# A change to a kernel

A Trainium2 kernel in raw Bass. Each change is traced through the code before it is run; then its result is given, and at the end why.

## The inputs

From the reference program:

~~~python
D_MODEL = 2048
BATCH = 1
SEQ = 256
DEPTH = 1
CHUNK = 64
D_MIX = D_MODEL
N_GROUPS = 4
GROUP_W = D_MIX // N_GROUPS
HEAD_DIM = 64
A_HEADS = GROUP_W // HEAD_DIM
A_HEAD_DIM = HEAD_DIM
A_LORA_W = 64
A_LORA_A = 64
A_LORA_G = 128
A_GN_EPS = A_HEAD_DIM * 1e-5
B_HEADS = GROUP_W // HEAD_DIM
B_HEAD_DIM = HEAD_DIM
IDX_HEADS = 4
IDX_DIM = 64
TOPK_MAX = 256
Q_BLOCK = 128
C_HEADS = GROUP_W // HEAD_DIM
C_HEAD_DIM = HEAD_DIM
LEFT_CHUNKS = 8
REL_CLIP = 256
D_HEADS = GROUP_W // HEAD_DIM
D_KEY_DIM = HEAD_DIM // 2
D_VAL_DIM = HEAD_DIM
RET_GN_EPS = 1e-5
D_FF = 256 * ((8 * D_MODEL // 3 + 255) // 256)
CONV_W = 3
LN_EPS = 1e-5
DEEPNORM_ALPHA = (2 * DEPTH) ** 0.25
DEEPNORM_BETA = (8 * DEPTH) ** -0.25
A_SPLITS = (GROUP_W, GROUP_W, GROUP_W, A_LORA_W, A_LORA_A, A_LORA_G)
B_SPLITS = (GROUP_W, B_HEAD_DIM, B_HEAD_DIM, IDX_HEADS * IDX_DIM, IDX_DIM, IDX_HEADS)
C_SPLITS = (GROUP_W, GROUP_W, GROUP_W)
A_COLS = sum(A_SPLITS)
B_COLS = sum(B_SPLITS)
def setup_inputs(seed: int = 0) -> dict:
    key = jax.random.key(seed)
    ks = iter(jax.random.split(key, 32))
    nrm = lambda shape, scale: jax.random.normal(next(ks), shape, F32) * scale
    L = DEPTH
    return {
        'x': nrm((BATCH, SEQ, D_MODEL), 1.0),
        'c': nrm((BATCH, D_MODEL), 1.0),
        'w_mod': nrm((L, D_MODEL, 6 * D_MODEL), 0.2 * D_MODEL ** -0.5),
        'b_mod': nrm((L, 6 * D_MODEL), 0.01),
        'w_in': nrm((L, D_MODEL, N_IN), D_MODEL ** -0.5),
        'rwkv_mu': jax.random.uniform(next(ks), (L, A_COLS), F32),
        'rwkv_w0': jax.random.uniform(next(ks), (L, GROUP_W), F32, -6.0, 1.0),
        'rwkv_w2': nrm((L, A_LORA_W, GROUP_W), 0.1 * A_LORA_W ** -0.5),
        'rwkv_a0': nrm((L, GROUP_W), 0.1),
        'rwkv_a2': nrm((L, A_LORA_A, GROUP_W), 0.1 * A_LORA_A ** -0.5),
        'rwkv_g2': nrm((L, A_LORA_G, GROUP_W), A_LORA_G ** -0.5),
        'rwkv_kk': 0.85 + nrm((L, GROUP_W), 0.05),
        'rwkv_ka': 1.0 + nrm((L, GROUP_W), 0.05),
        'rwkv_rk': nrm((L, A_HEADS, A_HEAD_DIM), 0.1),
        'rwkv_ln_g': 1.0 + nrm((L, GROUP_W), 0.02),
        'rwkv_ln_b': nrm((L, GROUP_W), 0.02),
        'chunk_rel_bias': nrm((L, C_HEADS, 2 * REL_CLIP + 1), 0.1),
        'w_out': nrm((L, D_MIX, D_MODEL), DEEPNORM_BETA * D_MIX ** -0.5),
        'ln1_g': 1.0 + nrm((L, D_MODEL), 0.02),
        'ln1_b': nrm((L, D_MODEL), 0.02),
        'w_up': nrm((L, D_MODEL, 2 * D_FF), D_MODEL ** -0.5),
        'conv_w': nrm((L, CONV_W, D_FF), CONV_W ** -0.5),
        'conv_b': nrm((L, D_FF), 0.02),
        'w_down': nrm((L, D_FF, D_MODEL), DEEPNORM_BETA * D_FF ** -0.5),
        'ln2_g': 1.0 + nrm((L, D_MODEL), 0.02),
        'ln2_b': nrm((L, D_MODEL), 0.02),
    }
def setup_inputs(seed=0):
    import zlib
    import numpy as np
    out = dict(_drawn_inputs(seed))
    spreads = {}
    factors = {'b_mod': 3.5,
     'rwkv_w2': 8.0,
     'rwkv_a0': 8.0,
     'rwkv_a2': 8.0,
     'rwkv_kk': 8.0,
     'rwkv_ka': 7.767,
     'rwkv_ln_g': 25.128,
     'rwkv_ln_b': 26.469,
     'chunk_rel_bias': 41.836,
     'ln1_g': 2.714,
     'ln1_b': 2.771,
     'conv_b': 8.0,
     'ln2_g': 22.997,
     'ln2_b': 22.07}
    for name, (base, spread) in spreads.items():
        noise = np.random.default_rng([zlib.crc32(name.encode()), seed]).standard_normal(out[name].shape)
        drawn = base * np.exp(spread * noise) if base else spread * noise
        out[name] = jnp.asarray(drawn.astype(out[name].dtype))
    for name, factor in factors.items():
        out[name] = (out[name] * factor).astype(out[name].dtype)
    return out
~~~

## The kernel

This version passes the check below. Parts that the changes do not touch are left out, as marked.

~~~python
import concourse.bass as bass
from concourse import mybir
from contextlib import ExitStack
D, T, P = 2048, 256, 128
KT = D // P
CHUNK, HD = 64, 64
GW = 512
HEADS = GW // HD
D_FF = 256 * ((8 * D // 3 + 255) // 256)
FT = D_FF // P
A_COLS, B_COLS, C_COLS, D_COLS = 3 * GW + 256, GW + 2 * HD + 4 * 64 + 64 + 4, 3 * GW, 2 * 256 + 2 * GW
B0, C0, D0 = A_COLS, A_COLS + B_COLS, A_COLS + B_COLS + C_COLS
# ... lines 13 to 18 left out
RING = 4
AHEAD = 3
# ... lines 21 to 27 left out
MOD_W = 1024
# ... lines 29 to 46 left out
GROUPS = 4
GROUP_CHUNKS = 7
FIRST_CHUNKS = (GROUPS - 1) * GROUP_CHUNKS
MODS_BESIDE_H = 2
K_BLOCK, R_BLOCK, V_BLOCK, QI_BLOCK, LORA = 0, 1, 2, 3, "lora"
A_TILES = {K_BLOCK: 4, LORA: 12, R_BLOCK: 0, V_BLOCK: 8}
def chunk_at(n):
    g, i = divmod(n, GROUP_CHUNKS)
    if g < GROUPS:
        b = [K_BLOCK, K_BLOCK, LORA, R_BLOCK, R_BLOCK, V_BLOCK, V_BLOCK][i]
        return (b, 4 * g, 4) if b == LORA else (b, 4 * g + 2 * (i in (1, 4, 6)), 2)
    if n < 4 * CH_IN:
        return QI_BLOCK, 4 * (n - GROUPS * GROUP_CHUNKS), 4
    b, j = divmod(n, CH_IN)
# ... lines 61 to 86 left out
def mods_at(n, half):
    if n < RW_FROM:
        return int(n >= FIRST_CHUNKS and (half == 1 or n >= GROUPS * GROUP_CHUNKS))
# ... lines 90 to 94 left out
def mod_turns():
    turns, part, q = {}, 4, 4 * KT + MODS_BESIDE_H
    for k in range(2 * N_IN_BLOCKS * CH_IN):
        stage = (k - 2 * RW_FROM) % len(RW)
        free = k < 2 * (RW_FROM - 5) or (3 <= stage <= 12 if k < 2 * RW_TO else k < 2 * AT_FROM + 4)
        if part <= 7 and q >= (part + 1) * KT and free:
            turns[divmod(k, 2)] = part
            part += 1
        q += mods_at(*divmod(k, 2))
# ... lines 104 to 107 left out
def encoder_layer(nc, x, c, w_mod, b_mod, w_in, rwkv_mu, rwkv_w0, rwkv_w2, rwkv_a0, rwkv_a2, rwkv_g2,
# ... lines 109 to 114 left out
    def sb(name, shape, off_kb, dt=f32):
        return nc.alloc_sbuf_tensor_at(name, shape, dt, offset=base + int(off_kb * 1024))
# ... lines 117 to 121 left out
    LN2G, LN2B = sb("LN2G", [P, D], 48), sb("LN2B", [P, D], 56)
    GB2, DGM2, ZT2 = sb("GB2", [P, D], 64), sb("DGM2", [P, 4, 512], 168), sb("ZT2", [P, 512], 76)
    FHI = sb("FHI", [P, FT, T], 80, f32r)
    FLO = sb("FLO", [P, FT, T], 80 + FT, f32r)
    MODR = sb("MODR", [P, RING, MOD_W], 80)
    ACC = sb("ACC", [P, 2, MOD_W], 96)
    PA = sb("PA", [P, 14, T], 104)
    DQK, DV, DG = sb("DQK", [P, 4, T], 104), sb("DV", [P, 2, GW], 108), sb("DG", [P, 2, GW], 112)
    BQ, BK = sb("BQ", [P, 4, T], 118), sb("BK", [P, 2, T], 122)
    BQI, BVW = sb("BQI", [P, 2, T], 124), sb("BVW", [P, 2, 68], 126)
    CQ, CK, CV = sb("CQ", [P, 4, T], 127), sb("CK", [P, 4, T], 131), sb("CV", [P, 2, GW], 135)
    W2A2, G2 = sb("W2A2", [P, GW], 139), sb("G2", [P, GW], 141)
    LNAG, LNAB = sb("LNAG", [P, GW], 147), sb("LNAB", [P, GW], 173)
    AL = sb("AL", [P, UNITS, T], 143)
    EM, SIG = sb("EM", [P, 2, P], 149), sb("SIG", [P, UNITS, T], 168.25)
# ... lines 137 to 142 stand in the diff
    YSU, YSQ = sb("YSU", [P, 2, P], 175), sb("YSQ", [P, 2, GW], 168.25)
    MST = sb("MST", [P, HD], 172.5)
    TB, RK = sb("TB", [P, 2, 2, P], 180), sb("RK", [P, T], 182)
    RH, SA = sb("RH", [P, P], 183), sb("SA", [P, P], 183.5)
    AR, BH, KH = sb("AR", [P, 2, 2, P], 184), sb("BH", [P, T], 186), sb("KH", [P, T], 187)
    RN, SQ = sb("RN", [P, 4, T], 188), sb("SQ", [P, 4, T], 154.25)
    PB, PTB = sb("PB", [P, 2, 384], 147), sb("PTB", [P, 2, 384], 150)
    SC, RL, SEL = sb("SC", [P, 384], 153), sb("RL", [P, 2, T], 154.5), sb("SEL", [P, 384], 156.5, bf16)
    STD, BIA = sb("STD", [P, 2, 384], 157.25), sb("BIA", [P, HEADS, T], 160.25)
    X0, X1 = sb("X0", [P, 2, D], 176), sb("X1", [P, 2, D], 176)
    YG = [sb(f"Y{g}", [P, 2, GW], 176 + 4 * i) for i, g in enumerate("ABCD")]
    YA, YD = YG[0], YG[3]
    XT, HTMP = sb("XT", [P, KT, T], 120), sb("HTMP", [P, 4, T], 172)
    XR, GB1 = sb("XR", [P, 2, D], 104), sb("GB1", [P, D], 120)
# ... lines 157 to 161 left out
    SM = sb("SM", [P, 224], 199.875)
# ... lines 163 to 165 left out
    def cf(name, n=128):
        return CFT[:, CF[name]:CF[name] + n]
    def cb(name, n=128, i=0):
        return CBT[:, CB[name] + i * 128:CB[name] + i * 128 + n]
    def pc(name, i=0):
        return PCOL[:, PR[name] + i:PR[name] + i + 1]
    def bc(ap, shape):
        return ap.unsqueeze(len(shape) - 1).broadcast_to(shape)
    IDENT, ONES, HEADS2, FLIP = cf("ident"), cf("ones"), cf("heads2"), cf("flip")
    IDB = cb("ident")
    OMU, CC = SM[:, 0:14], SM[:, 16:32]
    KMID, NKMID, IMID = SM[:, 32:34], SM[:, 34:36], SM[:, 36:38]
    BON = SM[:, 40:56]
    NM, SUM, REC = SM[:, 56:72], SM[:, 72:104], SM[:, 104:120]
# ... lines 180 to 185 stand in the diff
        def sem(name):
            return ctx.enter_context(nc.semaphore(name))
        G = [ctx.enter_context(nc.psum_tensor(f"G{i}", [P, 512], f32)) for i in range(4)]
        M = [ctx.enter_context(nc.psum_tensor(f"M{i}", [P, 512], f32)) for i in range(4)]
        raw_in = [sem(f"raw_in{i}") for i in range(RING)]
        mod_in = [sem(f"mod_in{i}") for i in range(RING)]
        hi_done, lo_done = sem("hi_done"), sem("lo_done")
        w_used = sem("w_used")
        evac = [sem("evac_even"), sem("evac_odd")]
        mod_done, mod_sum, mod_col = sem("mod_done"), sem("mod_sum"), sem("mod_col")
        c_in, cf_in, x_in, prow_in = sem("c_in"), sem("cf_in"), sem("x_in"), sem("prow_in")
        late_in, lnp_in, ln2_in, bias_in = sem("late_in"), sem("lnp_in"), sem("ln2_in"), sem("bias_in")
        pcol_pe, pcol_done, silu_c = sem("pcol_pe"), sem("pcol_done"), sem("silu_c")
        xt_pe, xt_act = sem("xt_pe"), sem("xt_act")
        h_new, h_hi, h_lo = sem("h_new"), sem("h_hi"), sem("h_lo")
        mixed, gates = sem("mixed"), sem("gates")
        kn_sq, kn_pe, kn_sqrt = sem("kn_sq"), sem("kn_pe"), sem("kn_sqrt")
        rw_pe, rw_act, rw_dve = sem("rw_pe"), sem("rw_act"), sem("rw_dve")
        lora_pe, prep_dve, prep_act = sem("lora_pe"), sem("prep_dve"), sem("prep_act")
        lnab_in = sem("lnab_in")
        centred, squared, var_sum, std_done = sem("centred"), sem("squared"), sem("var_sum"), sem("std_done")
        a_gate, a_done = sem("a_gate"), sem("a_done")
        ix_pe, ix_act, ix_dve, sel_done = sem("ix_pe"), sem("ix_act"), sem("ix_dve"), sem("sel_done")
        at_s, at_max, at_exp, at_turn, at_pt, at_pv, at_y = (sem("at_" + n) for n in
                                                            ("s", "max", "exp", "turn", "pt", "pv", "y"))
        ret_s, ret_m, ret_pv, ret_y, d_done = (sem("ret_" + n) for n in ("s", "m", "pv", "y", "done"))
        y_pe, y_hi, y_lo = sem("y_pe"), sem("y_hi"), sem("y_lo")
        gb_dve, gb_pe, gb_act = sem("gb_dve"), sem("gb_pe"), sem("gb_act")
        ln_var, ln_std, zn_done, zn_pe = sem("ln_var"), sem("ln_std"), sem("zn_done"), sem("zn_pe")
        x1_done = sem("x1_done")
        conv_cp, g_pre, g_sig = sem("conv_cp"), sem("g_pre"), sem("g_sig")
# ... lines 217 to 222 stand in the diff
        EV0 = EV[-2:]
        EV1 = [EV0[0] + 4, EV0[1] + 4]
        EV2 = [EV1[0] + 4 * N_UP, EV1[1] + 2 * N_UP]
        def raw_count(n):
            double = sum(1 for m in range(n % RING, n + 1, RING) if m // CH_IN == 5)
            return 16 * (n // RING + 1 + double)
        RAW_SHIFT = raw_count(N0_OUT) - 16 * (N0_OUT // RING + 1)
        def pair(b):
            if b == V_BLOCK:
                return M[0], M[1]
            return (M[2],) if b == LORA else (G[2 * (b % 2)], G[2 * (b % 2) + 1])
        def out_pair(b):
            return G[2 * (b % 2)], G[2 * (b % 2) + 1]
        def wide(w, s):
# ... lines 237 to 245 left out
        def _(sp):
            sp.dma_start(CCOL, c.rearrange("a (p t) -> (a p) t", t=KT)).then_inc(c_in, 16)
            sp.dma_start(CFT[:, :], const_f).then_inc(cf_in, 16)
            xv = x.rearrange("a (t p) d -> (a p) t d", p=P)
            for t in range(2):
                sp.dma_start(X0[:, t, :], xv[:, t, :]).then_inc(x_in, 16)
# ... lines 252 to 272 left out
            for n in range(N0_OUT):
                b, kt, kts = chunk_at(n)
                if n == 0:
                    sp.wait_ge(mod_done, 10)
                if n == FIRST_CHUNKS + 3:
# ... lines 278 to 282 left out
                if n == FIRST_CHUNKS + 5:
# ... lines 284 to 293 left out
                if n == AT_FROM + AHEAD:
# ... lines 295 to 300 left out
            with sp.Fori(0, N_UP) as i:
                for j in range(2 * CH_IN):
                    half, jj = divmod(j, CH_IN)
# ... lines 304 to 324 left out
        def _(pool):
# ... lines 326 to 329 left out
            for q in range(4 * KT):
                m, t = divmod(q, KT)
                if q >= RING:
                    pool.wait_ge(mod_done, q - RING + 1)
                pool.dma_start(MODR[:, t % RING, :].rearrange("p (s n) -> p s n", s=2),
                               wm6[:, t, 0:2, m * 512:(m + 1) * 512]).then_inc(mod_in[t % RING], 16)
            def parts(first, last):
                with pool.Fori(first, last) as m:
                    for t in range(KT):
                        pool.wait_ge(mod_done, m * KT + (t - RING + 1))
                        pool.dma_start(MODR[:, t % RING, :], wm[:, t, ds(m * MOD_W, MOD_W)])\
                            .then_inc(mod_in[t % RING], 16)
            parts(4, MOD_PARTS - 2)
            pool.wait_ge(d_done, 1)
            pool.wait_ge(mod_done, MODS_IN)
# ... lines 345 to 350 left out
            def last_parts(i, ks):
                for k in ks:
                    pool.wait_ge(mod_done, i * 8 + (MODS_IN + k - RING + 1))
                    row, m = i * 4 + k // 2, MOD_PARTS - 2 + k % 2
                    pool.dma_start(MODR2[:, k % RING:k % RING + 1, :], wm[:, ds(row, 1), m * MOD_W:(m + 1) * MOD_W])\
                        .then_inc(mod_in[k % RING], 16)
# ... lines 357 to 363 left out
            for n, c0 in enumerate(range(0, D, 512)):
                for t in range(2):
                    pool.wait_ge(x1_done, 2 * n + t + 1)
                    pool.tensor_tensor(X1[:, t, c0:c0 + 512], X1[:, t, c0:c0 + 512], LN1B[:, c0:c0 + 512], ALU.add)\
# ... lines 368 to 371 left out
            for n in range(2):
                cols = slice(n * (D // 2), (n + 1) * (D // 2))
                pool.wait_ge(scaled, n + 1)
                pool.tensor_tensor(X1[:, 1, cols], X1[:, 1, cols], LN2B[:, cols], ALU.add).then_inc(out_ready[1], 1)
        @block.scalar
        def _(act):
            def split_hi(n):
                if n >= N_ALL:
                    return
                s = n % RING
                act.wait_ge(raw_in[s], raw_count(n))
                if n >= RING:
                    act.wait_ge(w_used, n - RING + 1)
                if n // CH_IN == 5:
                    for dst, src in dup_views(WHI, s):
                        ins = act.activation(dst, src, ACT.Copy)
                    ins.then_inc(hi_done, 1)
                else:
                    act.activation(WHI[:, s, :, :], RAW[:, s, :, :], ACT.Copy).then_inc(hi_done, 1)
            def split_hi_at(s, groups, n):
                act.wait_ge(raw_in[s], groups * 16 + (RAW_SHIFT + 16))
                act.wait_ge(w_used, n + (1 - RING))
                act.activation(WHI[:, s, :, :], RAW[:, s, :, :], ACT.Copy).then_inc(hi_done, 1)
            act.wait_ge(c_in, 16)
            act.activation(CSG, CCOL, ACT.Sigmoid).then_inc(silu_c, 1)
            for g, (dst, n) in enumerate([(PCOL[:, 0:122], 122), (PCOL[:, 128:248], 120), (BMC[:, :], 96)]):
                act.wait_ge(pcol_pe, g + 1)
                act.activation(dst, M[g][:, 0:n], ACT.Copy).then_inc(pcol_done, 1)
# ... lines 400 to 411 stand in the diff
                act.wait_ge(w_used, DONE_AT[b])
                banks = pair(b)
                if b in A_TILES:
                    for i in range(2 * len(banks)):
                        j = A_TILES[b] + i
                        act.activation(PA[:, j, :], banks[i // 2][:, (i % 2) * T:(i % 2) * T + T],
                                       ACT.Copy, scale=OMU[:, j:j + 1]).then_inc(mixed, 1)
                    return
                e = evac[b % 2]
                if b == QI_BLOCK:
                    act.activation(BQI[:, :, :], banks[0][:, :], ACT.Copy).then_inc(e, 1)
                elif b in (4, 6):
                    for i in range(2):
                        act.activation((BQ if b == 4 else CQ)[:, 2 * i:2 * i + 2, :], banks[i][:, :], ACT.Copy,
                                       scale=HD ** -0.5).then_inc(e, 1)
                elif b == 5:
                    act.activation(BK[:, :, :], banks[0][:, :], ACT.Copy).then_inc(e, 1)
                    act.activation(BVW[:, :, :], banks[1][:, 0:256].rearrange("p (t n) -> p t n", t=2)[:, :, 0:68],
                                   ACT.Copy).then_inc(e, 1)
                elif b == 7:
                    for i in range(2):
                        act.activation(CK[:, 2 * i:2 * i + 2, :], banks[i][:, :], ACT.Copy).then_inc(e, 1)
                elif b in (8, 10):
                    for i in range(2):
                        act.activation((CV if b == 8 else DV)[:, i, :], banks[i][:, :], ACT.Copy).then_inc(e, 1)
# ... lines 437 to 468 left out
            def rwkv(u, stage):
                def pe():
                    act.wait_ge(rw_pe, step(RW, stage, u))
                if stage == "turn":
                    pe()
                    act.activation(TB[:, :, :, :], M[2][:, :], ACT.Copy)
                    act.activation(VTA[:, :, u * P:(u + 1) * P], M[3][:, 0:256], ACT.Copy)
                    act.activation(BON.rearrange("p (c h) -> p c h", c=2)[:, :, 2 * u:2 * u + 2],
                                   M[3][:, 256:260], ACT.Copy).then_inc(rw_act, 1)
                elif stage == "rhs0":
                    pe()
                    act.activation(RH[:, :], M[2][:, 0:128], ACT.Copy).then_inc(rw_act, 1)
                elif stage == "sa0":
                    pe()
                    act.activation(SA[:, :], M[3][:, 0:128], ACT.Copy).then_inc(rw_act, 1)
                elif stage == "state":
                    pe()
                    act.activation(YA[:, 0, u * P:(u + 1) * P], M[0][:, 0:128], ACT.Copy).then_inc(rw_act, 1)
                elif stage == "rhs1":
                    pe()
                    act.activation(RH[:, 0:64], M[2][:, 0:64], ACT.Copy)
                    act.activation(RH[:, 64:128], M[3][:, 0:64], ACT.Copy).then_inc(rw_act, 1)
                    if u + 1 < UNITS:
                        decays(u + 1)
                elif stage == "sa1":
                    pe()
                    act.activation(SA[:, :], M[0][:, 0:128], ACT.Copy).then_inc(rw_act, 1)
                elif stage == "y1":
                    pe()
                    act.activation(YA[:, 1, u * P:u * P + 64], M[2][:, 0:64], ACT.Copy)
                    act.activation(YA[:, 1, u * P + 64:(u + 1) * P], M[3][:, 0:64], ACT.Copy).then_inc(rw_act, 1)
# ... lines 500 to 512 left out
            def attention(g, h):
# ... lines 514 to 523 left out
                if 1 <= h <= HEADS:
# ... lines 525 to 528 left out
                    act.activation(PTB[:, i % 2, :], M[2][:, 0:384], ACT.Copy).then_inc(at_pt, 1)
            def retention(a):
                if a == 4:
                    act.wait_ge(ret_pv, HEADS)
                    for t in range(2):
                        act.activation(YD[:, t, :], M[2 + t][:, :], ACT.Copy).then_inc(ret_y, 1)
# ... lines 535 to 538 left out
            for n in range(FIRST_CHUNKS, N0_OUT):
                for half in range(2):
# ... lines 541 to 543 left out
                    if half == 1:
                        split_hi(n + AHEAD)
# ... lines 546 to 554 left out
                    elif kind == "attention":
                        attention(*divmod(a, HEADS + 2))
# ... lines 557 to 565 left out
            def y_tiles(rs):
                for r in rs:
                    act.wait_ge(y_pe, r + 1)
                    act.activation(HHI[:, 2 * r:2 * r + 2, :], M[r % 4][:, :], ACT.Copy).then_inc(y_hi, 1)
# ... lines 570 to 573 left out
            for n in range(N0_OUT, N0_OUT + 4):
                split_hi(n + AHEAD)
            y_tiles((6, 7))
            for n in range(N0_OUT + 4, N0_OUT + 6):
                split_hi(n + AHEAD)
            for nb in range(4):
                act.wait_ge(gb_pe, nb + 1)
                act.activation(GB1[:, nb * 512:(nb + 1) * 512], M[nb][:, :], ACT.Copy).then_inc(gb_act, 1)
            for n in range(N0_OUT + 6, N0_UP):
                split_hi(n + AHEAD)
# ... lines 584 to 587 left out
            for kt in range(KT):
                act.wait_ge(h_new, KT + kt + 1)
                act.activation(HHI[:, kt, :], HTMP[:, kt % 4, :], ACT.Copy).then_inc(h_hi, 1)
                if kt in EARLY:
                    split_hi(N0_UP + AHEAD + EARLY.index(kt))
            def up_block(i, early=0):
                for j in range(2 * CH_IN):
                    if j >= early:
                        split_hi_at((j + AHEAD) % RING, i * (2 * CH_IN // RING) + (N0_UP + j + AHEAD) // RING,
                                    i * (2 * CH_IN) + (N0_UP + j + AHEAD))
# ... lines 598 to 605 left out
                    if j == 2 * CH_IN - 1:
                        act.wait_ge(x1_done, 16)
                        act.wait_ge(evac[1], i * 2 + (EV1[1] + 2))
                        act.activation(FHI[:, ds(i * 4, 4), :], GF[:, :, :], ACT.Copy).then_inc(f_hi, 1)
# ... lines 610 to 612 left out
            for n in range(N0_DOWN, N_ALL):
                split_hi(n + AHEAD)
                if n == N0_DOWN:
                    act.wait_ge(gb_pe, 8)
                    act.wait_ge(w_used, N0_DOWN)
                    for nb in range(4):
                        act.activation(GB2[:, nb * 512:(nb + 1) * 512], M[nb][:, :], ACT.Copy).then_inc(gb_act, 1)
# ... lines 620 to 624 left out
        def _(dve):
# ... lines 626 to 631 left out
            def split_lo(n):
                if n >= N_ALL:
                    return
                s = n % RING
                dve.wait_ge(hi_done, n + 1)
                if n // CH_IN == 5:
                    for (dst, src), (h, _) in zip(dup_views(WLO, s), dup_views(WHI, s)):
                        ins = dve.tensor_tensor(dst, src, h.bitcast(f32), ALU.subtract)
                    ins.then_inc(lo_done, 1)
                else:
                    dve.tensor_tensor(WLO[:, s, :, :], RAW[:, s, :, :], WHI[:, s, :, :].bitcast(f32),
                                          ALU.subtract).then_inc(lo_done, 1)
            def split_lo_at(s, n):
                dve.wait_ge(hi_done, n + 1)
                dve.tensor_tensor(WLO[:, s, :, :], RAW[:, s, :, :], WHI[:, s, :, :].bitcast(f32),
                                  ALU.subtract).then_inc(lo_done, 1)
            def mod_add(m, t):
                q = m * KT + t
                dve.wait_ge(mod_in[t % RING], 16 * (q // RING + 1))
                a, w, ck = ACC[:, m % 2, :], MODR[:, t % RING, :], CC[:, t:t + 1]
                if t == 0:
                    if m >= 2:
                        dve.wait_ge(mod_sum, m - 1)
                    ins = dve.tensor_scalar(a, w, ck, None, ALU.mult)
                else:
                    dve.wait_ge(mod_done, q)
                    ins = dve.scalar_tensor_tensor(a, w, ck, a, ALU.mult, ALU.add)
                ins.then_inc(mod_done, 1)
            def mod_cols(m):
                dve.wait_ge(mod_sum, m + 1)
                if m < GROUPS:
                    two = lambda a: a[:, 0:32].rearrange("p (s k) -> p s k", s=2)[:, :, 4 * m:4 * m + 4]
                    dve.tensor_tensor(two(MC), M[3][:, 0:8].rearrange("p (s k) -> p s k", s=2), two(BMC), ALU.add)\
                       .then_inc(mod_col, 1)
                    return
                at = slice(8 * m, 8 * m + 8)
                dve.tensor_tensor(MC[:, at], M[3][:, 0:8], BMC[:, at], ALU.add)\
                   .then_inc(mod_col, 1)
            dve.wait_ge(silu_c, 1)
# ... lines 671 to 678 stand in the diff
            mark(dve.tensor_scalar(BMC[:, SC2:96], BMC[:, SC2:96], 1.0, None, ALU.add))
            settle()
            def h_split(kt, done):
                dve.wait_ge(h_hi, done + kt + 1)
                dve.tensor_tensor(HLO[:, kt, :], HTMP[:, kt % 4, :], HHI[:, kt, :].bitcast(f32), ALU.subtract)\
                   .then_inc(h_lo, 1)
            dve.wait_ge(xt_act, 8)
            def h_new_tile(kt):
                if kt >= 4:
                    dve.wait_ge(h_lo, kt - 3)
# ... lines 689 to 695 stand in the diff
                    h_new_tile(kt)
                for kt in (4 * g, 4 * g + 1):
# ... lines 698 to 714 stand in the diff
                    for i in range(2 * len(banks)):
                        j = A_TILES[b] + i
                        dve.wait_ge(mixed, MIXED[b] + 2 * (i // 2) + 2)
                        dve.scalar_tensor_tensor(PA[:, j, 1:T], banks[i // 2][:, (i % 2) * T:(i % 2) * T + T - 1],
                                                 pc("mu", j), PA[:, j, 1:T], ALU.mult, ALU.add).then_inc(e, 1)
                elif b == 9:
                    dve.wait_ge(w_used, DONE_AT[b])
                    for i in range(2):
                        dve.tensor_tensor(DQK[:, 2 * i:2 * i + 2, :], banks[i][:, :],
                                          cf("decay", 1024)[:, i * 512:(i + 1) * 512], ALU.mult).then_inc(e, 1)
                elif b == 11:
                    dve.wait_ge(gates, 4)
                    for i in range(2):
                        dve.tensor_tensor(DG[:, i, :], DG[:, i, :], banks[i][:, :], ALU.mult).then_inc(e, 1)
# ... lines 729 to 746 left out
            def cumulate(u):
                r, k = PA[:, u, :], PA[:, 4 + u, :]
                for i in range(2):
                    s = SIG[:, u, i * P:(i + 1) * P]
                    mark(dve.tensor_tensor_scan(CU[:, i, 1:129], s, s, 0.0, ALU.add, ALU.bypass))
                mark(dve.scalar_tensor_tensor(KKN[:, :], k, pc("kk", u), RN[:, u, :], ALU.mult, ALU.mult))
                mark(dve.tensor_scalar(TA[:, :], AL[:, u, :], -1.0, pc("ka", u), ALU.add, ALU.mult))
# ... lines 754 to 757 left out
                mark(dve.scalar_tensor_tensor(TA[:, :], TA[:, :], 1.0, k, ALU.add, ALU.mult))
# ... lines 759 to 766 left out
            def rwkv(u, stage):
# ... lines 768 to 779 left out
                elif stage == "gram":
# ... lines 781 to 790 left out
                    idb = IDENT.unsqueeze(1).broadcast_to((P, 4, P))
                    done(dve.tensor_tensor(DI[:, :, :], XI[:, :, :], idb, ALU.add))
# ... lines 793 to 798 left out
                    mark(dve.tensor_tensor(DT[:, :, :], DT[:, :, :], idb, ALU.add))
# ... lines 800 to 804 left out
                elif stage.startswith("dx"):
                    pe()
                    last = stage == f"dx{LEVELS}"
                    if not last:
                        done(dve.tensor_tensor(DI[:, :, :].rearrange("p a n -> p (a n)"), M[0][:, :],
                                               DI[:, :, :].rearrange("p a n -> p (a n)"), ALU.add))
                    ins = dve.tensor_tensor(DT[:, :, :].rearrange("p a n -> p (a n)"), M[1][:, :],
                                            DT[:, :, :].rearrange("p a n -> p (a n)"), ALU.add)
# ... lines 813 to 826 left out
                elif stage == "state":
                    pe()
                    for h in range(2):
                        p0 = 64 * h
                        ins = dve.tensor_scalar(MST[p0:p0 + 64, :], M[1][p0:p0 + 64, p0:p0 + 64],
                                                EP[p0:p0 + 64, 0, 128:129], IMID[p0:p0 + 64, 1:2],
                                                ALU.mult, ALU.mult)
                    done(ins)
            def head_norm(part, y, squares, s, count, eps):
# ... lines 836 to 839 left out
                if part == 0:
                    mark(dve.tensor_reduce(s1, yv, AX.X, ALU.add))
# ... lines 842 to 844 left out
                    dve.tensor_tensor(yv, yv, spread(s1), ALU.add).then_inc(centred, 1)
                elif part == 1:
                    dve.wait_ge(squared, count)
                    mark(dve.tensor_reduce(s2, sv, AX.X, ALU.add))
                    settle()
                    dve.tensor_scalar(s2, s2, 1.0 / HD, eps, ALU.mult, ALU.add).then_inc(var_sum, 1)
# ... lines 851 to 855 left out
            def finish(u, f):
# ... lines 857 to 871 left out
                elif f == 3:
                    dve.wait_ge(lnab_in, 16)
                    settle()
                    mark(dve.tensor_tensor(y, y, two(LNAB), ALU.add))
                    settle()
                    mark(dve.tensor_tensor(y, y, v, ALU.add))
# ... lines 878 to 883 left out
            def indexer(i):
# ... lines 885 to 889 left out
                t, h = divmod(i, 4)
# ... lines 891 to 895 left out
                dve.scalar_tensor_tensor(sc, RL[:, i % 2, 0:w], W4[:, i:i + 1],
                                         sc if h else CBT[:, CB["band"] + a:CB["band"] + a + w],
                                         ALU.mult, ALU.add).then_inc(ix_dve, 1)
            def best_keys(rnd):
                t, r = divmod(rnd, TOPK // 8)
# ... lines 901 to 910 left out
            def attention(g, h):
# ... lines 912 to 918 left out
                if h in (5, 9):
# ... lines 920 to 928 left out
                    for t in range(2):
                        ins = dve.tensor_tensor(
                            YG[2 - g][:, t, h0 * HD:(h0 + 4) * HD].rearrange("p (h n) -> p h n", n=HD),
                            o[:, :, t, :], bc(REC[:, 8 * t + h0:8 * t + h0 + 4], (P, 4, HD)), ALU.mult)
# ... lines 933 to 944 left out
            def gate_rows(col, dgm, nbs=range(4)):
                for nb in nbs:
                    dve.tensor_tensor(dgm[:, nb, :].rearrange("p (a n) -> p a n", a=4),
                                      IDENT.unsqueeze(1).broadcast_to((P, 4, P)),
                                      bc(MC[:, col + 4 * nb:col + 4 * nb + 4], (P, 4, P)), ALU.mult)\
                       .then_inc(gb_dve, 1)
            q = 4 * KT + MODS_BESIDE_H
            turns, last_turn = mod_turns(), None
            for n in range(FIRST_CHUNKS, N0_OUT):
                for half in range(2):
                    for _ in range(mods_at(n, half)):
                        mod_add(*divmod(q, KT))
                        q += 1
                    ld = rw_stage(n, half)[1].startswith("ld")
                    if half == 1 and not ld:
                        split_lo(n + AHEAD)
# ... lines 961 to 972 left out
                    elif kind == "attention":
                        attention(*divmod(a, HEADS + 2))
# ... lines 975 to 978 left out
                    if half == 1 and ld:
                        split_lo(n + AHEAD)
# ... lines 981 to 983 left out
                    if kind == "attention" and 13 <= a < 17:
                        dve.wait_ge(mod_col, 6)
# ... lines 986 to 993 left out
            def two_parts(col):
                dve.wait_ge(mod_sum, col // 8 + 2)
                dve.tensor_tensor(MC[:, col:col + 16], M[3][:, 0:16], BMC[:, col:col + 16], ALU.add)\
                   .then_inc(mod_col, 2)
# ... lines 998 to 1010 left out
            for b in range(N_OUT_BLOCKS):
                for j in range(CH_IN):
                    split_lo(N0_OUT + b * CH_IN + j + AHEAD)
# ... lines 1014 to 1019 left out
                for t in range(2):
                    mark(dve.tensor_tensor(ZT1[:, :], G[2 * (b % 2) + t][:, :], GB1[:, at], ALU.mult))
                    settle()
                    mark(dve.scalar_tensor_tensor(X1[:, t, at], XR[:, t, at], ALPHA, ZT1[:, :], ALU.mult, ALU.add))
# ... lines 1024 to 1039 left out
            dve.wait_ge(mod_col, MOD_PARTS - 2)
# ... lines 1041 to 1043 left out
            mark(dve.tensor_tensor(SHB, SHB, MC[:, SH2:SH2 + KT], ALU.add))
# ... lines 1045 to 1047 left out
            for kt in range(KT):
# ... lines 1049 to 1052 left out
                dve.tensor_scalar(HTMP[:, kt % 4, :], M[kt // 2 % 4][:, (kt % 2) * T:(kt % 2) * T + T],
                                  SCG[:, kt:kt + 1], SHB[:, kt:kt + 1], ALU.mult, ALU.add).then_inc(h_new, 1)
                if kt >= 2:
                    h_split(kt - 2, KT)
                if kt in EARLY:
                    split_lo(N0_UP + AHEAD + EARLY.index(kt))
# ... lines 1059 to 1062 left out
            def up_block(i, mods, early=0):
                own[0], own[1] = n_own, i * OWN_UP
                for j in range(2 * CH_IN):
                    if j >= early:
                        split_lo_at((j + AHEAD) % RING, i * (2 * CH_IN) + (N0_UP + j + AHEAD))
                    if mods and j % 2:
                        k = j // 2
                        dve.wait_ge(mod_in[k % RING], i * 32 + (16 * MODS_IN // RING + 16 * (k // RING + 1)))
                        dve.wait_ge(conv_cp, i + 1)
                        dve.wait_ge(mod_done, i * 8 + (MODS_IN + k - 1))
                        a = ACC2[:, k % 2, :]
                        dve.scalar_tensor_tensor(a, MODR2[:, k % RING, :], CC4[:, k // 2:k // 2 + 1], a,
                                                 ALU.mult, ALU.add).then_inc(mod_done, 1)
                    if j == 0:
                        if mods:
                            dve.wait_ge(mod_done, i * 8 + MODS_IN)
                            dve.tensor_copy(CC4, CC[:, ds(i * 4, 4)])
# ... lines 1080 to 1083 left out
                    if j == CH_IN - 1:
                        dve.wait_ge(conv_cp, i + 1)
                        for k in range(4):
                            g = G[k // 2][:, (k % 2) * T:(k % 2) * T + T]
                            dve.wait_ge(g_pre, i * 4 + (2 * (k // 2) + 2))
                            mark(dve.scalar_tensor_tensor(GF[:, k, 1:T], g[:, 0:T - 1], CONV[:, 8 + k:9 + k],
                                                          GF[:, k, 1:T], ALU.mult, ALU.add))
                        settle()
                        for k in range(4):
                            g = G[k // 2][:, (k % 2) * T:(k % 2) * T + T]
                            dve.scalar_tensor_tensor(GF[:, k, 2:T], g[:, 0:T - 2], CONV[:, 12 + k:13 + k],
                                                     GF[:, k, 2:T], ALU.mult, ALU.add).then_inc(evac[0], 1)
# ... lines 1096 to 1118 left out
            dve.wait_ge(mod_col, MOD_PARTS)
# ... lines 1120 to 1125 left out
            for b in range(N_DOWN_BLOCKS):
                for j in range(CH_DOWN):
                    n = N0_DOWN + b * CH_DOWN + j
                    split_lo(n + AHEAD)
                at = slice(b * 512, (b + 1) * 512)
                dve.wait_ge(w_used, N0_DOWN + (b + 1) * CH_DOWN)
                for t in range(2):
                    mark(dve.tensor_tensor(ZT2[:, :], G[2 * (b % 2) + t][:, :], GB2[:, at], ALU.mult))
                    settle()
                    mark(dve.scalar_tensor_tensor(X1[:, t, at], X1[:, t, at], ALPHA, ZT2[:, :], ALU.mult, ALU.add))
# ... lines 1136 to 1147 left out
            for t in (1, 0):
                for n in range(2):
# ... lines 1150 to 1158 left out
                    else:
                        dve.scalar_tensor_tensor(x1, x1, rstd(t), LN2B[:, halves[n]], ALU.mult, ALU.add)\
                            .then_inc(out_ready[0], 1)
        @block.tensor
        def _(pe):
            def mm(out_, l, r, start=False, stop=False):
                return pe.matmul(out_, l, r, start=start, stop=stop, skip_group_check=True)
# ... lines 1166 to 1173 left out
            def tm(s, kk, kt, banks, start, stop, ahi=None, alo=None):
                ahi, alo = (HHI, HLO) if ahi is None else (ahi, alo)
                for t in range(2):
                    lh, ll = (a[:, kt, t * P:(t + 1) * P] for a in (ahi, alo))
                    mm(banks[t][:, :], lh, WHI[:, s, kk, :], start=start)
                    mm(banks[t][:, :], lh, WLO[:, s, kk, :])
                    ins = mm(banks[t][:, :], ll, WHI[:, s, kk, :], stop=stop)
                return ins
            def mod_reduce(m, acc=ACC, at=0):
                for q in range(8):
                    ins = mm(M[3][:, at + q:at + q + 1], acc[:, m % 2, q * P:(q + 1) * P], ONES[:, 0:1],
                             start=True, stop=True)
                ins.then_inc(mod_sum, 1)
            pe.wait_ge(cf_in, 16)
# ... lines 1188 to 1207 stand in the diff
                if half == 0:
                    pe.wait_ge(lo_done, n + 1)
                    if b in A_TILES:
                        pe.wait_ge(xt_act, 8)
                        pe.wait_ge(pcol_done, 3)
                        pe.wait_ge(h_lo, kt + kts)
                    elif kt == 0:
                        pe.wait_ge(evac[b % 2], EV[b - 2])
                if kts == 4:
                    for kk in (2 * half, 2 * half + 1):
                        ins = fm(s, kk, kt + kk, banks, kt + kk == 0, kt + kk == KT - 1, 2, wide)
                    if half == 1:
                        ins.then_inc(w_used, 1)
                    return
                kk = half
# ... lines 1223 to 1239 left out
            def setup(what):
# ... lines 1241 to 1250 left out
                elif what == "norms":
                    pe.wait_ge(mod_col, 4)
# ... lines 1253 to 1258 left out
            def rwkv(u, stage):
# ... lines 1260 to 1266 left out
                if stage == "turn":
# ... lines 1268 to 1272 left out
                    for q, src in enumerate((BH, KH)):
                        for i in range(2):
                            pe.transpose(M[2][:, (2 * q + i) * P:(2 * q + i + 1) * P], src[:, i * P:(i + 1) * P], IDENT)
                    for i in range(2):
                        pe.transpose(M[3][:, i * P:(i + 1) * P], PA[:, 8 + u, i * P:(i + 1) * P], IDENT)
# ... lines 1278 to 1348 left out
            def indexer(i):
                t, h = divmod(i, 4)
# ... lines 1351 to 1357 left out
            def attention(g, h):
# ... lines 1359 to 1379 left out
                if 1 <= h <= HEADS:
# ... lines 1381 to 1384 left out
                    for b in range(3):
                        ins = pe.transpose(M[2][:, b * P:(b + 1) * P], PB[:, i % 2, b * P:(b + 1) * P], IDENT)
                    ins.then_inc(at_turn, 1)
                if h >= 2:
# ... lines 1389 to 1391 left out
                    if hh % 4 == 0:
                        pe.wait_ge(at_y, i // 4) if i else pe.wait_ge(mod_col, 8)
# ... lines 1394 to 1410 left out
                        r, t = slice(32 * (h % 4), 32 * (h % 4) + 32), h // 4
                        o = M[h % 2]
                        mm(o[:, 0:256], DQK[r, 2 + t, 0:128], DQK[r, t, :], start=True, stop=True)
                        mm(o[:, 256:384], DQK[r, 2 + t, 128:256], DQK[r, t, 128:256], start=True, stop=True)\
                            .then_inc(ret_s, 1)
                    if h >= 1:
                        hh = h - 1
                        pe.wait_ge(ret_m, hh + 1)
                        hc, st = slice(hh * HD, (hh + 1) * HD), STD[:, hh % 2, :]
                        mm(M[2][:, hc], st[:, 0:128], DV[:, 0, hc], start=True, stop=True)
                        mm(M[3][:, hc], st[:, 128:256], DV[:, 0, hc], start=True)
                        mm(M[3][:, hc], st[:, 256:384], DV[:, 1, hc], stop=True).then_inc(ret_pv, 1)
            def norm_d(part):
                pass
# ... lines 1425 to 1433 stand in the diff
                            pe.wait_ge(rw_act, UNITS * len(RW_ACT))
                        pe.wait_ge(mod_done, (m + 1) * KT)
                        pe.wait_ge(mod_col, m)
                        mod_reduce(m)
                    u, stage = rw_stage(n, half)
                    kind, a = mix_step(n, half)
                    if (n, half) in SETUP:
                        setup(SETUP[n, half])
                    elif stage:
                        rwkv(u, stage)
                    elif kind == "indexer":
                        indexer(2 * a)
                        indexer(2 * a + 1)
                    elif kind == "attention":
                        attention(*divmod(a, HEADS + 2))
# ... lines 1449 to 1458 left out
            def y_tiles(rs):
                for r in rs:
                    if r >= 4:
                        pe.wait_ge(y_lo, r - 3)
                    for q in range(4):
                        kt, t = 2 * r + q // 2, q % 2
                        y = YG[kt // 4][:, t, (kt % 4) * P:(kt % 4 + 1) * P]
                        ins = pe.transpose(M[r % 4][:, q * P:(q + 1) * P], y, IDENT)
# ... lines 1467 to 1488 left out
            pe.wait_ge(mod_done, MODS_IN)
            pe.wait_ge(gb_act, 4)
            for m in (8, 9):
                mod_reduce(m, at=8 * (m % 2))
            for b in range(1, N_OUT_BLOCKS):
                w_out_chunks(b, range(CH_IN))
            pe.wait_ge(mod_col, 10)
            pe.wait_ge(zn_done, 2)
            for r in range(8):
                if r >= 4:
                    pe.wait_ge(h_new, KT + 2 * (r - 3))
                for q in range(4):
                    kt, t = 2 * r + q // 2, q % 2
                    ins = pe.transpose(M[r % 4][:, q * P:(q + 1) * P], X1[:, t, kt * P:(kt + 1) * P], IDENT)
# ... lines 1503 to 1517 left out
            pe.wait_ge(mod_done, MOD_PARTS * KT)
            for m in (MOD_PARTS - 2, MOD_PARTS - 1):
                mod_reduce(m, ACC2, 8 * (m % 2))
            up_block(UP_MODS + 1)
            pe.wait_ge(mod_col, MOD_PARTS)
# ... lines 1523 to 1590 left out
~~~

## The check

Each version is built for the chip and then run in the instruction-level simulator with its race detector on. The run must end, and the outputs must be finite and agree with the reference within bounds. A version can fail by a data race, a semaphore race, a deadlock, NaN or inf, wrong values, a read of memory that it has not written, or a refusal by the build. The simulator fills memory that was never written with NaN and refuses most reads of bytes that still belong to an earlier tile. The race detector takes semaphore waits and drains, with what follows from them, as order. Queue order serves between TensorE's matmuls and transposes, except in the row-tile case below; on another engine it does not order a compute instruction's write after an earlier compute instruction's read, whatever the distance. It also counts as data races, when nothing orders them, two engines on one PSUM bank and 32-partition quadrant, reads included; two matmuls from different row tiles of one tiling mode into one bank and quadrant; and two Pool instructions in which different Q7 cores both read or both write the same 16 partitions, the cores being counted from each operand's start partition. A wait on an engine's compute instruction covers its earlier compute instructions. Most reads of SBUF or PSUM bytes last written under another tensor's name are refused, padding included.

## Change 1, to the kernel above

~~~diff
--- before.py
+++ after.py
@@ -137,6 +137,7 @@
     KKN, TA = sb("KKN", [P, T], 150), sb("TA", [P, T], 151)
     CU, EP = sb("CU", [P, 2, 129], 152), sb("EP", [P, 2, 129], 153.0625)
     LT, DI, DT = sb("LT", [P, 4, P], 154.25), sb("DI", [P, 4, P], 156.25), sb("DT", [P, 4, P], 158.25)
+    CW, ROWS = sb("CW", [P, KT, 32], 158.25), sb("ROWS", [P, 512], 160.25)
     XI, ET = sb("XI", [P, 4, P], 160.25), sb("ET", [P, 4, P], 162.25)
     GTR, FTR = sb("GTR", [P, 4, P], 154.25), sb("FTR", [P, 4, P], 156.25)
     VTA = sb("VTA", [P, 2, GW], 164.25)
@@ -180,6 +181,7 @@
     S1, S2, RS = SM[:, 120:136], SM[:, 136:152], SM[:, 152:168]
     W4, T8, CSG, EPS = SM[:, 168:176], SM[:, 176:184], SM[:, 184:200], SM[:, 200:203]
     CCOL, CC4 = SM[:, 204:220], SM[:, 184:188]
+    SELC = SM[:, 220:222]
     BST, MV = SM[:, 56:104], SM[:, 104:112]
     SCG, SHB, CONV = SM[:, 120:136], SM[:, 136:152], SM[:, 152:168]
     with ExitStack() as ctx:
@@ -217,6 +219,7 @@
         f_hi, f_lo = sem("f_hi"), sem("f_lo")
         out_ready, out_sent, scaled = [sem("out_ready0"), sem("out_ready1")], sem("out_sent"), sem("scaled")
         dve_own, zeroed, evac_lora = sem("dve_own"), sem("zeroed"), sem("evac_lora")
+        c_wide, rows_act = sem("c_wide"), sem("rows_act")
         EV = []
         for b in range(N_IN_BLOCKS):
             EV.append(N_EVAC_IN[b] + (EV[b - 2] if b >= 2 else 0))
@@ -400,12 +403,18 @@
             for r in range(8):
                 act.wait_ge(xt_pe, r + 1)
                 act.activation(XT[:, 2 * r:2 * r + 2, :], G[r % 4][:, :], ACT.Copy).then_inc(xt_act, 1)
-            for n in range(AHEAD):
+            def mod_rows(g):
+                act.wait_ge(mod_done, (g + 1) * KT)
+                act.activation(ROWS[:, :], M[3][:, :], ACT.Copy).then_inc(rows_act, 1)
+            for n in range(AHEAD - 1):
                 split_hi(n)
+            mod_rows(0)
+            split_hi(AHEAD - 1)
             for kt in range(KT):
                 if kt and kt % 4 == 0:
                     for n in range((kt // 4 - 1) * GROUP_CHUNKS, kt // 4 * GROUP_CHUNKS):
                         split_hi(n + AHEAD)
+                    mod_rows(kt // 4)
                 act.wait_ge(h_new, kt + 1)
                 act.activation(HHI[:, kt, :], HTMP[:, kt % 4, :], ACT.Copy).then_inc(h_hi, 1)
             def evac_in(b):
@@ -671,8 +680,9 @@
             dve.wait_ge(c_in, 16)
             mark(dve.tensor_tensor(CC, CCOL, CSG, ALU.mult))
             settle()
-            for t in range(KT):
-                mod_add(0, t)
+            dve.wait_ge(cf_in, 16)
+            dve.tensor_tensor(SELC, IDENT[:, 0:64:32], IDENT[:, 64:128:32], ALU.add).then_inc(c_wide, 1)
+            dve.tensor_copy(CW[:, :, :], bc(CC, (P, KT, 32))).then_inc(c_wide, 1)
             dve.wait_ge(pcol_done, 3)
             mark(dve.tensor_scalar(OMU, PCOL[:, 0:14], -1.0, 1.0, ALU.mult, ALU.add))
             mark(dve.tensor_scalar(BMC[:, SC1:SH2], BMC[:, SC1:SH2], 1.0, None, ALU.add))
@@ -689,7 +699,8 @@
                 dve.tensor_scalar(HTMP[:, kt % 4, :], XT[:, kt, :], MC[:, SC1 + kt:SC1 + kt + 1],
                                   MC[:, SH1 + kt:SH1 + kt + 1], ALU.mult, ALU.add).then_inc(h_new, 1)
             for g in range(GROUPS):
-                mod_add(g + 1, 0)
+                if g == GROUPS - 1:
+                    mod_add(GROUPS, 0)
                 mod_cols(g)
                 dve.wait_ge(mod_col, g + 1)
                 for kt in (4 * g, 4 * g + 1):
@@ -698,17 +709,16 @@
                     h_split(kt, 0)
                 for kt in (4 * g + 2, 4 * g + 3):
                     h_new_tile(kt)
-                mod_add(g + 1, 1)
+                if g == GROUPS - 1:
+                    mod_add(GROUPS, 1)
                 for kt in (4 * g + 2, 4 * g + 3):
                     h_split(kt, 0)
                 if g == 0:
                     for n in range(AHEAD):
                         split_lo(n)
                 if g < GROUPS - 1:
-                    for t in range(MODS_BESIDE_H, KT):
-                        mod_add(g + 1, t)
-                        if t % 2:
-                            split_lo(g * GROUP_CHUNKS + t // 2 - 1 + AHEAD)
+                    for i in range(GROUP_CHUNKS):
+                        split_lo(g * GROUP_CHUNKS + i + AHEAD)
             def evac_in(b):
                 e, banks = evac_lora if b == LORA else evac[b % 2], pair(b)
                 if b in A_TILES:
@@ -1188,20 +1198,35 @@
             pe.wait_ge(prow_in, 16 * 13)
             for g, n in enumerate((122, 120, 96)):
                 pe.transpose(M[g][:, 0:n], PROW[0:n, g, :], IDENT[0:n, 0:n]).then_inc(pcol_pe, 1)
-            pe.wait_ge(x_in, 32)
-            for r in range(8):
+            def x_tiles(r):
+                pe.wait_ge(x_in, 32)
                 if r >= 4:
                     pe.wait_ge(xt_act, r - 3)
                 for q in range(4):
                     kt, t = 2 * r + q // 2, q % 2
                     ins = pe.transpose(G[r % 4][:, q * P:(q + 1) * P], X0[:, t, kt * P:(kt + 1) * P], IDENT)
                 ins.then_inc(xt_pe, 1)
-            def first_parts(ms):
-                for m in ms:
-                    pe.wait_ge(mod_done, (m + 1) * KT)
-                    if m:
-                        pe.wait_ge(mod_col, m)
-                    mod_reduce(m)
+            def mod_row(g, t):
+                if t == 0 and g:
+                    pe.wait_ge(mod_col, g)
+                q = g * KT + t
+                pe.wait_ge(mod_in[t % RING], 16 * (q // RING + 1))
+                for s in range(2):
+                    p0 = 64 * (t % 2) + 32 * s
+                    ins = mm(M[3][p0:p0 + 32, :], CW[:, t, :], MODR[:, t % RING, s * 512:(s + 1) * 512],
+                             start=t < 2, stop=t >= KT - 2)
+                ins.then_inc(mod_done, 1)
+            def group_reduce(g):
+                pe.wait_ge(rows_act, g + 1)
+                for q in range(8):
+                    ins = mm(M[3][:, q:q + 1], ROWS[:, q % 4 * P:(q % 4 + 1) * P], SELC[:, q // 4:q // 4 + 1],
+                             start=True, stop=True)
+                ins.then_inc(mod_sum, 1)
+            pe.wait_ge(c_wide, 2)
+            for t in range(KT):
+                mod_row(0, t)
+                if 4 <= t < 12:
+                    x_tiles(t - 4)
             def w_in_half(n, half):
                 b, kt, kts = chunk_at(n)
                 s, banks = n % RING, pair(b)
@@ -1425,9 +1450,13 @@
             turns = mod_turns()
             for n in range(N0_OUT):
                 if n <= FIRST_CHUNKS and n % GROUP_CHUNKS == 0:
-                    first_parts((n // GROUP_CHUNKS,))
+                    group_reduce(n // GROUP_CHUNKS)
                 for half in range(2):
                     w_in_half(n, half)
+                    if n < FIRST_CHUNKS:
+                        g, i = divmod(2 * n + half, 2 * GROUP_CHUNKS)
+                        for t in range(KT * i // (2 * GROUP_CHUNKS), KT * (i + 1) // (2 * GROUP_CHUNKS)):
+                            mod_row(g + 1, t)
                     if (n, half) in turns:
                         m = turns[n, half]
                         if n >= RW_TO:
~~~

### Trace

1. The diff, in order:
- New SBUF names: `CW` (158.25 KiB), `ROWS` (160.25 KiB).
- `SELC = SM[:, 220:222]`.
- New semaphores `c_wide`, `rows_act`.
- ACT: `mod_rows(g)` waits on `mod_done`, copies `M[3]` into `ROWS`; called before `split_hi(2)` and at kt 4, 8, 12.
- DVE: builds `SELC` and `CW` in place of `mod_add(0, t)`.
- DVE: `mod_add(g + 1, 0/1)` remains only for g = 3; the inner adds for parts 1 to 3 go, and seven `split_lo` per group stay.
- PE: `x_tiles`, `mod_row`, `group_reduce` replace the plain x loop and `first_parts`; `mod_row` now increments `mod_done`.
- PE main loop: `group_reduce` at n = 0, 7, 14, 21, and `mod_row(g + 1, t)` spread over the halves of chunks 0 to 20.

2. Space and first writers. `CW` is 16·32·4 = 2048 bytes, 158.25 to 160.25; `ROWS` is 2048 bytes, 160.25 to 162.25. The printed names on those bytes are `DT`, `XI`, `STD`, `BIA`, which belong to the rwkv, retention and attention stages. `XT` ends at 136, `HTMP` is 172 to 176, `X0` is 176 to 192, so the early buffers are clear. `SM` has 224 columns and `CCOL` ends at 220, so 220:222 fits. `CW` and `SELC` are written by DVE, and PE waits `c_wide` 2. `CC` is settled before the copy and `cf_in` is awaited before `IDENT` is read. These close.

3. Do the values come out? `mod_row(0, t)` writes `p0 = 64 * (t % 2) + 32 * s`: t = 0 uses partitions 0 and 32, t = 1 uses 64 and 96, and t = 15 uses 64 and 96. `start=t < 2` gives each of the four quadrants exactly one start. The Trainium skill, page "PSUM — Partial Sum Buffer", says a first matmul clears the bits of the bank only in the quadrants it writes, so the start at 64 does not disturb 0. Every row of a quadrant is the same sum, because `CW` repeats cc 32 times. `SELC[:, 0]` is one at partitions 0 and 64, `SELC[:, 1]` at 32 and 96, so `q // 4` selects s and adds even and odd t. `ROWS` block `q % 4` gives the 128 columns. The output in `M[3][:, 0:8]` is what `mod_cols` reads. Values hold.

4. Bank order on `M[3]`. ACT reads after `mod_done` (g+1)·16. `group_reduce(g)` waits `rows_act` g+1, then writes. DVE reads after `mod_sum` g+1. `mod_row(g + 1, 0)` waits `mod_col` g+1. The printed early chunk banks are M[0], M[1], M[2] and G, so nothing else enters M[3]. All K are 128, so there is only one row tile. For groups fed by PE alone this closes.

5. Trip counts. For n = 0 half 0, i = 0, range(0, 1): t = 0. For n = 6 half 1, i = 13, range(14, 16): t = 14, 15. For n = 20 half 0, g = 2, i = 12: range(13, 14), t = 13 of group 3; half 1: t = 14, 15. Each group receives all 16. Could ACT's `mod_rows(1)` block PE? Before it, ACT has issued `split_hi` to 9, while PE needs only chunks 0 to 6 and `h_lo` 4 from kt 0 to 3. Closed. Likewise before `mod_rows(3)` ACT has split up to 23 and PE needs chunk 20. No deadlock appears.

6. Start: `x_tiles(t - 4)` runs for t 4 to 11, giving r 0 to 7; r = 4 waits `xt_act` 1, which ACT gives after its `pcol_pe` copies. Pool's q ≥ 4 waits `mod_done` q−3, now met by PE. SP's `mod_done` 10 likewise is met by PE only. Closed.

7. `mod_done` now has two producers: PE for counts 1 to 64, DVE from part 4 on. Is DVE's first increment ordered after PE's 64th? DVE at g = 3 issues `mod_add(GROUPS, 0)` before `mod_cols(3)`. Its waits, with m = 4, t = 0, q = 64: `mod_in[0]` ≥ 16·(16+1) = 272, and `mod_sum` ≥ 3. `mod_sum` 3 comes from `group_reduce(2)`, at n = 14, long before. There is no `mod_done` wait in the t == 0 branch.

8. Where does `mod_in[0]` 272 come from? The load of q = 64 is the first of `parts(4, ...)`, with wait 4·16 + (0 − 4 + 1) = 61. So it needs only `mod_row(3, 12)`, at n = 19 half 1 (i = 11, range(12, 13)).

9. Do the instructions ahead of it on DVE order more? The last is `split_lo(23)`, waiting `hi_done` 24; ACT's `split_hi(23)` waits `w_used` 23−4+1 = 20, that is, chunks 0 to 19. Chunk 20 carries `mod_row(3, 13)`, 14 and 15, counts 62 to 64, and nothing puts them before DVE's increment. The question of step 7 is answered: they are unordered.

10. Consequences. ACT `mod_rows(3)` waits `mod_done` 64: PE's 63 plus DVE's one meets it with `mod_row(3, 15)` outstanding, and ACT could read M[3] while PE writes it. Pool's q = 65 waits 62, which PE's 61 plus DVE's one can meet while `mod_row(3, 13)` still reads slot 1; q = 66 waiting for 63 has the same weakness. In the old code DVE alone made every increment here, in its own order, so a count named one instruction. Now waits 62, 63 and 64 can be met by different increments.

11. Remaining places. `mod_add(4, 1)` comes after `mod_cols(3)`, whose `mod_sum` 4 follows all PE rows, so it is sound. `ROWS` rewriting by `mod_rows(g + 1)` follows the PE reads through `mod_done`, and PE matmuls complete in order. `c_wide` has one producer.

12. Weighing. Arithmetic, space and progress hold. The fault is the mixed producers of `mod_done` around 61 to 64, present in the ordering on every schedule. The possible data races on `MODR` and `M[3]` are effects of it and need particular timing. The forecast is a semaphore race.

Verdict before the run: it fails with a semaphore race (chance of passing: 7 in 100).

### Result

The version failed with a semaphore race.

~~~text
SemaphoreRace: DVE (I-2611) increments semaphore 113:mod_done from 64 to 65 and is not ordered after Pool (I-11124)'s wait for it >= 62, which can be met by PE (I-5561) (incremented it to 62) and also by this update: on hardware the wait may pass after either.
~~~

## Trying a fix

Steps 7 to 10 found this. DVE I-2611 is `mod_add(GROUPS, 0)`, 64 to 65; PE I-5561 is `mod_row(3, 13)`; Pool I-11124 is q = 65, waiting for 62. A DVE wait on `mod_done` 64 orders the handover for waits 62, 63 and 64 alike.

~~~diff
--- before.py
+++ after.py
@@ -701,4 +701,5 @@
             for g in range(GROUPS):
                 if g == GROUPS - 1:
+                    dve.wait_ge(mod_done, GROUPS * KT)
                     mod_add(GROUPS, 0)
                 mod_cols(g)
~~~

DVE's first increment now follows PE's 64th, so it follows every increment counted by a wait up to 64. The new risk is deadlock: PE's `mod_row(3, 15)` needs chunk 20, whose split `lo_done` 21 and `h_lo` 12 DVE has already issued, and loads up to q = 63, whose waits PE meets. `mod_sum` 4 is not needed for it. A hidden clash in left-out lines over the bytes of `CW` or `ROWS` is the remaining doubt. Chance of passing: 88 in 100.

The patched version passed the check.

The pass confirms the added wait and that it brings no deadlock; the patched version was not run on a chip. The patch cures the fault and adds no more order than the wait for 64 needs. It gives up the overlap of `mod_add(GROUPS, 0)` with `mod_row(3, 13)` to `mod_row(3, 15)`. The doubt about `CW` and `ROWS` rested on left-out lines, and no clash appeared. No other printed place needs mending.

## Why change 1 failed

For a wait for at least a count, an increment that it did not count is safe when ordered after the wait, or after the increments that the wait counted. DVE's first increment had neither order.

A chip could be harmed (not run): a count of 62 made with DVE's help lets the load of q = 65 overwrite `MODR` slot 1 while `mod_row(3, 13)` may still be reading it.

The trace in hindsight. The forecast was right, by the right cause. Steps 7 to 10 decided it and hold. Step 2 is incomplete: `FLO` is also a printed name on those bytes. It starts at 80 + 44 = 124 KiB and takes 44 KiB, so it covers `CW` and `ROWS`; it belongs to the later up-projection stage, so the finding that the space is clear stands. The message names only the wait for 62. The waits for 63 and 64, the latter also in `mod_rows(3)`, are exposed in the same way by the code, and the patched version covers them too. Its pass bears out the arithmetic, space and progress found in steps 2 to 6 and 11, in the simulator.

To carry over. When part of a counter's increments moves to another engine, check for each wait near the handover that the new producer's first increment is ordered after that wait, or after the increments that the wait counted. Making the new producer wait for the old producer's last increment, as the patch does, is one way. Test each consumer's threshold near that point against the old count less one plus the new increment.
